# A change to a kernel

A Trainium2 kernel in raw Bass. Each change is traced through the code before it is run; then its result is given, and at the end why.

## The inputs

From the reference program:

~~~python
D_MODEL = 1024
BATCH = 1
SEQ = 256
DEPTH = 2
CTX_LEN = 256
GRID_W = 64
N_HEADS = 8
QK_NOPE = 64
QK_ROPE = 32
QK_DIM = QK_NOPE + QK_ROPE
V_DIM = 64
Q_LORA = 384
KV_LORA = 256
ROPE_BASE = 10000.0
Q_BLOCK = 128
ATTN_W = N_HEADS * V_DIM
ATTN_SCALE = QK_DIM ** -0.5
POOL_WINDOWS = (2, 4, 8, 16)
POOL_GROUPS = 4
POOL_GC = 128
POOL_W = POOL_GROUPS * POOL_GC
FFT_GROUPS = 4
FFT_GC = 128
FFT_W = FFT_GROUPS * FFT_GC
N_BRANCH = 3
OFF_Q = 0
OFF_KV = OFF_Q + Q_LORA
OFF_KR = OFF_KV + KV_LORA
OFF_POOL = OFF_KR + QK_ROPE
OFF_FFT = OFF_POOL + POOL_W
OFF_GATE = OFF_FFT + FFT_W
IN_COLS = OFF_GATE + N_BRANCH * D_MODEL
D_FF = 2816
N_EXPERTS = 8
TOP_K = 2
D_FF_EXPERT = 2816
N_DENSE = (DEPTH + 1) // 2
N_MOE = DEPTH // 2
EPS = 1e-6
kernel_name = "hybrid_mla_pool_fourier_moe_dit"
_drawn_inputs = setup_inputs
def setup_inputs(seed: int = 0) -> dict:
    key = jax.random.key(seed)
    ks = iter(jax.random.split(key, 40))
    D = D_MODEL
    def nrm(shape, scale):
        return jax.random.normal(next(ks), shape, jnp.float32) * scale
    def gain(shape):
        return 1.0 + nrm(shape, 0.02)
    return {
        'x': nrm((BATCH, SEQ, D), 1.0),
        'c': nrm((BATCH, D), 1.0),
        'ctx': nrm((BATCH, CTX_LEN, D), 1.0),
        'c_ctx': nrm((D,), 1.0),
        'w_mod': nrm((DEPTH, D, 6 * D), 0.5 * D ** -0.5),
        'b_mod': nrm((DEPTH, 6 * D), 0.02),
        'g_norm1': gain((DEPTH, D)),
        'w_in': nrm((DEPTH, D, IN_COLS), D ** -0.5),
        'b_gate': nrm((DEPTH, N_BRANCH * D), 0.02),
        'g_q': gain((DEPTH, Q_LORA)),
        'w_uq': nrm((DEPTH, Q_LORA, N_HEADS, QK_DIM), Q_LORA ** -0.5),
        'g_kv': gain((DEPTH, KV_LORA)),
        'w_ukv': nrm((DEPTH, KV_LORA, N_HEADS, QK_NOPE + V_DIM), KV_LORA ** -0.5),
        'w_pool': nrm((DEPTH, POOL_GROUPS, POOL_GC, POOL_GC), POOL_GC ** -0.5),
        's_pool': 1.0 + nrm((DEPTH, POOL_W), 0.1),
        'w_oa': nrm((DEPTH, ATTN_W, D), ATTN_W ** -0.5),
        'w_ob': nrm((DEPTH, POOL_W, D), POOL_W ** -0.5),
        'w_oc': nrm((DEPTH, FFT_W, D), FFT_W ** -0.5),
        'w_out': nrm((DEPTH, D, D), D ** -0.5),
        'g_norm2': gain((DEPTH, D)),
        'ffn_w1': nrm((N_DENSE, D, D_FF), D ** -0.5),
        'ffn_w3': nrm((N_DENSE, D, D_FF), D ** -0.5),
        'ffn_w2': nrm((N_DENSE, D_FF, D), D_FF ** -0.5),
        'moe_router': nrm((N_MOE, D, N_EXPERTS), D ** -0.5),
        'moe_bias': nrm((N_MOE, N_EXPERTS), 0.01),
        'moe_w1': nrm((N_MOE, N_EXPERTS, D, D_FF_EXPERT), D ** -0.5),
        'moe_w3': nrm((N_MOE, N_EXPERTS, D, D_FF_EXPERT), D ** -0.5),
        'moe_w2': nrm((N_MOE, N_EXPERTS, D_FF_EXPERT, D), D_FF_EXPERT ** -0.5),
        'g_final': gain((D,)),
    }
def setup_inputs(seed=0):
    import zlib
    import numpy as np
    out = dict(_drawn_inputs(seed))
    spreads = {}
    factors = {'ctx': 3.38,
     'g_norm1': 5.706,
     'b_gate': 8.0,
     'g_q': 8.0,
     'g_kv': 8.0,
     'g_norm2': 3.626,
     'moe_bias': 3.604,
     'g_final': 2.732}
    for name, (base, spread) in spreads.items():
        noise = np.random.default_rng([zlib.crc32(name.encode()), seed]).standard_normal(out[name].shape)
        drawn = base * np.exp(spread * noise) if base else spread * noise
        out[name] = __import__('jax').numpy.asarray(drawn.astype(out[name].dtype))
    for name, factor in factors.items():
        out[name] = (out[name] * factor).astype(out[name].dtype)
    return out
~~~

## The kernel

This version passes the check below. Parts that the changes do not touch are left out, as marked.

~~~python
import concourse.bass as bass
from concourse import mybir
from concourse.alu_op_type import AluOpType as ALU
ACT = mybir.ActivationFunctionType
F32 = mybir.dt.float32
F32R = mybir.dt.float32r
I32 = mybir.dt.int32
U32 = mybir.dt.uint32
AX = mybir.AxisListType.X
P = 128
D = 1024
KD = D // P
SEQ = 256
T = 2 * SEQ
# ... lines 15 to 20 left out
Q_LORA = 384
KV_LORA = 256
KQ = Q_LORA // P
KKV = KV_LORA // P
SCALE = float(QK) ** -0.5
GROUPS = 4
PAD = 8
PW = SEQ + 2 * PAD
BRANCH_W = 512
KB = BRANCH_W // P
# ... lines 31 to 36 left out
SPLIT_BLOCKS = 16
DIRECT_BLOCKS = 8
STAGE = 11
SPLIT = 3
# ... lines 41 to 48 stand in the diff
UP_FIRST = 12
DOWN = [list(range(UP_FIRST)), list(range(UP_FIRST, NF))]
USLOTS = UP_FIRST
CW = 256
# ... lines 53 to 57 left out
LINE = 512
# ... lines 59 to 64 left out
    for layer in range(DEPTH):
# ... lines 66 to 76 left out
        self.first, self.step, at, ends = {}, {}, 0, set()
# ... lines 78 to 94 left out
    def tile(self, *key):
        return self.number[self.first[key + ("end",)]]
# ... lines 97 to 100 left out
EARLY_MODS = 2 * KD
# ... lines 102 to 124 left out
def direct_stream():
    out = []
    for layer in range(DEPTH):
        out += [("pool", layer), ("v", layer), ("head", layer, 0)]
        for h in range(HEADS):
            if h % 2 == 1 and h + 1 < HEADS:
                out.append(("head", layer, (h + 1) // 2))
            out.append(("proj", layer, h))
        out += [("proj", layer, n) for n in range(HEADS, NM // 2)]
    return out
# ... lines 135 to 141 stand in the diff
    "t_full": _ITEMS, "pT": _ITEMS, "pv": _ITEMS, "br_a": 2 * HEADS,
    "gate": KD * BRANCHES, "o_full": KD * BRANCHES, "o_used": KD * BRANCHES, "y_add": 2 * KD,
    "y_hi": KD, "y_lo": KD, "x_mix": KD,
}
# ... lines 146 to 160 left out
def load_order(walk, direct_at):
    out, seen = [], set()
    def add(item):
# ... lines 164 to 166 left out
    def tile(*key):
        for u in range(walk.first[key] // SPLIT_BLOCKS, walk.first[key + ("end",)] // SPLIT_BLOCKS + 1):
            add(("s", u))
    for layer in range(DEPTH):
# ... lines 171 to 192 left out
def build(nc, A):
# ... lines 194 to 198 left out
    class Region:
        def __init__(self, at):
            self.at = at
        def line(self):
            self.at = -(-self.at // LINE) * LINE
        def take(self, name, shape, dtype=F32):
            size = 4
            for n in shape[1:]:
                size *= n
            if size >= LINE:
                self.line()
            t = nc.alloc_sbuf_tensor_at(name, shape, dtype, offset=self.at)
            self.at = -(-(self.at + size) // 32) * 32
            assert self.at <= end, (name, self.at - end)
            return t
    fixed = Region(base)
# ... lines 215 to 219 left out
    before = fixed.take("before", [P, P])
# ... lines 221 to 223 left out
    mod = fixed.take("mod", [P, DEPTH, 2, MODS])
    b_mod = fixed.take("b_mod", [P, DEPTH, MODS])
    gains = fixed.take("gains", [P, 2 * DEPTH + 1, KD])
    coef = fixed.take("coef", [P, 2 * DEPTH, 2, KD])
    b_gate = fixed.take("b_gate", [P, DEPTH, BRANCHES * KD])
    half_b = fixed.take("half_b", [P, DEPTH, BRANCHES * KD])
    s_pool = fixed.take("s_pool", [P, DEPTH, GROUPS])
    g_q = fixed.take("g_q", [P, DEPTH, KQ])
    g_kv = fixed.take("g_kv", [P, DEPTH, KKV])
    router = fixed.take("router", [P, KD, EXPERTS])
# ... lines 234 to 239 stand in the diff
    stage = dense.take("stage", [P, DENSE_STAGE, SPLIT_BLOCKS * P])
    whi = dense.take("whi", [P, DENSE_SPLIT, SPLIT_BLOCKS, P], F32R)
    wlo = dense.take("wlo", [P, DENSE_SPLIT, SPLIT_BLOCKS, P], F32R)
    wlo_last = dense.at - SPLIT_BLOCKS * P * 4
    dw_at = dense.at
    dw = dense.take("dw", [P, DIRECT, DIRECT_BLOCKS, P])
    gw_at = dense.at
    gw = dense.take("gw", [P, 2, D])
    crow_at = dense.at
    crow = dense.take("crow", [P, 2, D])
    aside = Region(gw_at)
    qT = aside.take("qT", [P, 2, T])
    prob = aside.take("prob", [P, 2, T])
    pT = aside.take("pT", [P, 2, T])
    v_a = aside.take("v_a", [P, 2, HEADS * VD])
    assert aside.at == dense.at
# ... lines 256 to 263 stand in the diff
    on_tables.line()
    rt_at = on_tables.at
    rt = on_tables.take("rt", [P, T])
    assert on_tables.at <= dense.at
    mw_a = Region(dense.at).take("mw_a", [P, EARLY_UNITS // 2, 2, GC])
    h_hi = dense.take("h_hi", [P, KD, T], F32R)
    h_lo_at = dense.at
    h_lo = dense.take("h_lo", [P, KD, T], F32R)
    free = dense.at
# ... lines 273 to 289 stand in the diff
    ym_hi = Region(free + KB * T * 4).take("ym_hi", [P, KD, T], F32R)
    nr = Region(free)
    var = nr.take("var", [P, T // P])
    std = nr.take("std", [P, T // P])
# ... lines 294 to 297 left out
    sq_between = Region(h_lo_at).take("sq_between", [P, 3, T])
# ... lines 299 to 355 left out
    ps = [nc.alloc_psum_tensor(f"ps{b}", [P, 512], F32) for b in range(8)]
# ... lines 357 to 360 left out
    def S(name):
        if name not in sems:
            sems[name] = nc.alloc_semaphore(name)
        return sems[name]
# ... lines 365 to 373 left out
    def c0(layer):
        return 0 if layer == 0 else SEQ
    def streams(layer):
        return (0, 1) if layer == 0 else (1,)
    def tile_c0(layer, j):
        return 0 if TILES[j] in ("kv0", "kv1", "kr") else c0(layer)
# ... lines 380 to 394 left out
    def earlier(name, layer):
        return FIRST_LAYER[name] if layer else 0
# ... lines 397 to 402 left out
    def nth(tag):
        return [t for t, _ in norms].index(tag)
# ... lines 405 to 414 left out
    TABLES = 8
# ... lines 416 to 421 left out
    def _(sp):
# ... lines 423 to 427 left out
        tables = [
# ... lines 429 to 459 left out
        for at, (kind, n) in enumerate(load_order(walk, direct_at)):
# ... lines 461 to 492 left out
    def _(act):
# ... lines 494 to 516 left out
        def root(tag, first):
            n = T - first
            act.wait_ge(S("norm_var"), nth(tag) + 1)
            act.activation(std[:, 0:n // P], var[:, 0:n // P], ACT.Sqrt).then_inc(S("norm_std"), 1)
        def norm(tag, first):
# ... lines 522 to 534 left out
            def hi(k):
                act.wait_ge(S("norm_hf"), scaled(tag, k))
                if shared(tag, k):
                    act.wait_ge(S("norm_hf2"), KD // 2 * nth(tag) + k // 2 + 1)
                act.activation(h_hi[:, k, first:T], hslot(k, n), ACT.Copy).then_inc(S("norm_hhi"), 1)
            if tag == "n1_0":
                act.wait_ge(S("first_coef"), 2)
            else:
                act.wait_ge(S("norm_coef"), 2 * nth(tag) + 2)
            for k in range(KD):
# ... lines 545 to 550 left out
                act.wait_ge(S("norm_nt"), KD * nth(tag) + k + 1)
                if k >= slots:
                    act.wait_ge(S("norm_hlo"), KD * nth(tag) + k - slots + 1)
# ... lines 554 to 560 left out
        def row_copy(g):
            act.wait_ge(S("mod_rows"), g + 1)
            act.activation(m_rows[:, g * GC:(g + 1) * GC], ps[2 + g][:, :], ACT.Copy).then_inc(S("m_rows"), 1)
# ... lines 564 to 568 left out
        for layer in range(DEPTH):
            lc = c0(layer)
# ... lines 571 to 580 left out
            for j, name in enumerate(TILES):
                split_hi(walk.units_up_to("in", layer, j) + 1)
                if name == "kr":
                    continue
                a = tile_c0(layer, j)
                act.wait_ge(S("walked"), walk.tile("in", layer, j))
                src = ps[j % 2][:, 0:T - a]
                if name.startswith("kv"):
                    dst = pkv[:, int(name[2]), a:T]
# ... lines 590 to 596 stand in the diff
                    dst = pool_in[:, int(name[4]), a // SEQ:2, PAD:PAD + SEQ]
                    src = src.rearrange("p (s t) -> p s t", t=SEQ)
                act.activation(dst, src, ACT.Copy).then_inc(S("in_evac"), 1)
                if name == "q2":
                    for i in range(KKV + KQ):
                        s0 = 0 if i < KKV else lc
                        if i == 0:
                            act.wait_ge(S("in_evac"), earlier("in_evac", layer) + 5)
                        if i >= 2:
# ... lines 606 to 621 stand in the diff
                               scale=s_pool[:, layer, g:g + 1]).then_inc(S("br_b"), 1)
            def query_rows(h):
                act.wait_ge(S("qk_full"), qk_full(layer, "q", h))
                at = head_at(h)[0]
                act.activation(qT[at:at + NOPE, h % 2, lc:T], ps[7][at:at + NOPE, 0:T - lc], ACT.Copy).then_inc(S("qk_rows"), 1)
            def key_rows(h):
                act.wait_ge(S("qk_full"), qk_full(layer, "k", h))
                if h < 2:
                    act.wait_ge(S("kr"), earlier("kr", layer) + 6)
                at = head_at(h)[0]
                act.activation(kT[at:at + NOPE, h % 2, :], ps[7][at:at + NOPE, :], ACT.Copy).then_inc(S("qk_rows"), 1)
            for t in range(T // P):
# ... lines 634 to 636 left out
                act.activation(v_rows(t), ps[2 + t % 2][:, :], ACT.Copy).then_inc(S("v_sb"), 1)
            todo = items(layer)
# ... lines 639 to 647 left out
            def probs_t(n):
# ... lines 649 to 652 left out
                act.activation(pT[:, n % 2, 0:keys], ps[4 + n % 2][:, 0:keys], ACT.Copy).then_inc(S("pT"), 1)
# ... lines 654 to 681 left out
            def merged_hi(j):
                act.wait_ge(S("y_add"), earlier("y_add", layer) + KD + j + 1)
                act.activation(ym_hi[:, j, lc:T], yacc[:, j, lc:T], ACT.Copy, scale=0.5).then_inc(S("y_hi"), 1)
# ... lines 685 to 695 left out
            if layer == 0:
                def hidden_hi(i):
# ... lines 698 to 700 left out
                    act.activation(u_hi[:, i % USLOTS, :], fu[:, i % 2, :], ACT.Copy).then_inc(S("u_hi"), 1)
                for half, ks in enumerate(DOWN):
                    for i in ks:
                        split_hi(walk.units_up_to("upu", i) + 1)
                        act.wait_ge(S("walked"), walk.tile("upg", i))
                        if i == 0:
                            act.wait_ge(S("norm_hlo"), KD * nth("n2_0") + KD)
# ... lines 708 to 716 left out
        for n in range(4):
            act.wait_ge(S("ht_full"), n + 1)
            act.activation(htok_hi[:, n % 2, n // 2 * 512:n // 2 * 512 + 512], ps[n % 3][:, :], ACT.Copy).then_inc(S("htok_hi"), 1)
        act.sem_inc(S("e_used"), SPLIT)
        def experts(p):
            used = S("e_used")
            def hi(v0, w):
                act.wait_ge(S(f"e_in{w % STAGE}"), passed("e_in", p) + v0 * 16 + 16 * (w // STAGE + 1))
                act.wait_ge(used, passed("e_used", p) + v0 * STAGE + (w + 1))
                act.activation(ehi[:, w % SPLIT, :], estage[:, w % STAGE, :], ACT.Copy).then_inc(S("e_hi_done"), 1)
            def gathered_rows(e, x):
                for f in range(2):
                    act.wait_ge(S("ga_full"), passed("ga_full", p) + e * 2 + (2 * x + f + 1))
                    act.activation(xrow[:, f * 512:f * 512 + 512], ps[5 + f][:, :], ACT.Copy).then_inc(S("xrow"), 1)
# ... lines 731 to 801 left out
        def last_rows_hi(tag):
            act.wait_ge(S("e_used"), SPLIT + MOE_UNITS)
            slot = w_slot[:, (EXPERTS - 1) % 2:(EXPERTS - 1) % 2 + 1]
# ... lines 805 to 817 left out
    def _(dve):
# ... lines 819 to 843 left out
        def norm(tag, first):
# ... lines 845 to 856 left out
            def lo(k):
                dve.wait_ge(S("norm_hhi"), KD * nth(tag) + k + 1)
                dve.tensor_tensor(h_lo[:, k, first:T], hslot(k, n), h_hi[:, k, first:T], ALU.subtract)\
                    .then_inc(S("norm_hlo"), 1)
            layer, i = int(tag[3]), int(tag[1]) - 1
            def second_half(k):
                if k >= 4:
                    dve.wait_ge(S("norm_hlo"), KD * nth(tag) + k - 3)
                dve.wait_ge(S("norm_nt"), KD * nth(tag) + k + 1)
                dve.tensor_scalar(hslot(k, n)[:, SEQ:T], nt[:, k % 2, SEQ:T], coef[:, 2 * layer + i, 1, k:k + 1],
                                  mod[:, layer, 1, 3 * i * KD + k:3 * i * KD + k + 1], ALU.mult, ALU.add).then_inc(S("norm_hf2"), 1)
            for k in range(KD):
# ... lines 869 to 873 left out
                if k >= 2:
                    dve.wait_ge(S("norm_hf"), scaled(tag, k - 2))
                    if shared(tag, k):
                        dve.wait_ge(S("norm_hf2"), KD // 2 * nth(tag) + (k - 1) // 2)
                dve.tensor_tensor(nt[:, k % 2, 0:n], xT[:, k, first:T], ps[6][:, 0:n], ALU.mult).then_inc(S("norm_nt"), 1)
# ... lines 879 to 895 left out
        def early_mods(half):
            dve.wait_ge(S("mod_turned"), 2 * half + 2)
            cols = slice(GT * half, GT * half + GT)
            rows = ps[7][:, 0:2 * EARLY_MODS].rearrange("p (i j s) -> p i j s", s=2, i=2)
            bias = b_mod[:, 0, 0:EARLY_MODS].rearrange("p (i j) -> p i j", i=2)
            for s in (0, 1):
                to = mod[:, 0, s, 0:EARLY_MODS].rearrange("p (i j) -> p i j", i=2)
                dve.tensor_tensor(to[:, :, cols], rows[:, :, cols, s], bias[:, :, cols], ALU.add).then_inc(S("mods"), 1)
            dve.wait_ge(S("mods"), 2 * half + 2)
            for s in (0, 1):
                dve.scalar_tensor_tensor(coef[:, 0, s, cols], mod[:, 0, s, KD + GT * half:KD + GT * half + GT], 1.0, gains[:, 0, cols],
                                         ALU.add, ALU.mult).then_inc(S("norm_coef" if half else "first_coef"), 1)
        def mods(layer, first, last):
            dve.wait_ge(S("mod_unit"), unit[0])
            for s in (0, 1):
                upto = min(last, 2 * KD) if layer == 1 and s == 0 else last
                dve.tensor_tensor(mod[:, layer, s, first:upto], mod[:, layer, s, first:upto], b_mod[:, layer, first:upto],
                                  ALU.add).then_inc(S("mods"), 1)
        unit = [0]
        def cond_rows(times):
            dve.wait_ge(S("crow_t"), times)
            dve.scalar_tensor_tensor(crow[:, :, :], crow[:, :, :], 1.0, gw[:, :, :], ALU.add, ALU.mult).then_inc(S("crow"), 1)
            dve.wait_ge(S("crow"), times)
        def mod_units(*key):
            for _ in range(mod_plan().get(key, 0)):
                u = unit[0]
                dve.wait_ge(S(f"mod_in{u % 2}"), 16 * (u // 2 + 1))
                rows = gw[:, u % 2, :]
# ... lines 924 to 926 left out
                for s in mod_streams(layer, j):
                    dst = rows if s == 1 else junk[key[0]][:, :]
# ... lines 929 to 936 left out
        dve.tensor_scalar(cond_t[:, :, :], cond[:, :, :], 0.5, None, ALU.mult).then_inc(S("cond"), 1)
# ... lines 938 to 942 left out
        dve.tensor_reduce(pick[:, :], ident[:, :].rearrange("p (j q) -> p q j", q=TILE_W)[:, 0:2, :], AX, ALU.add).then_inc(S("cond"), 1)
# ... lines 944 to 947 left out
        dve.tensor_scalar(half_b[:, :, :], b_gate[:, :, :], 0.5, None, ALU.mult).then_inc(S("half_b"), 1)
        early_mods(0)
        for layer in range(DEPTH):
            lc = c0(layer)
# ... lines 952 to 954 left out
            for j, name in enumerate(TILES):
                split_lo(walk.units_up_to("in", layer, j) + 1)
                if name == "kr":
                    dve.wait_ge(S("walked"), walk.tile("in", layer, j))
                    dve.wait_ge(S("tables"), 16 * TABLES)
                    for to, frm, slot in ((64, 64, 0), (64, 96, 1), (0, 0, 1), (0, 32, 0)):
                        dve.tensor_tensor(kT[to:to + ROPE, slot, :], ps[j % 2][frm:frm + ROPE, :], rope[frm:frm + ROPE, :], ALU.mult)\
                            .then_inc(S("kr"), 1)
                    for to, slot in ((64, 0), (0, 1)):
# ... lines 964 to 983 stand in the diff
                        if i in (0, KKV):
                            dve.wait_ge(S("lrstd"), earlier("lrstd", layer) + (1 if i == 0 else 2))
                        dve.scalar_tensor_tensor(rows, rows, gain, lstd[:, 0 if i < KKV else 1, s0:T], ALU.mult, ALU.mult)\
                            .then_inc(S("lnorm"), 1)
# ... lines 988 to 1001 stand in the diff
                dve.wait_ge(S("qk_full"), qk_full(layer, "q", h))
                to = head_at(h)[1]
                dve.tensor_tensor(qT[to:to + ROPE, h % 2, lc:T], ps[7][to:to + ROPE, 0:T - lc], rope[to:to + ROPE, lc:T], ALU.mult)\
# ... lines 1005 to 1007 left out
                dve.tensor_tensor(rt[to:to + ROPE, lc:T], ps[7][to + ROPE:to + 2 * ROPE, 0:T - lc], rope[to + ROPE:to + 2 * ROPE, lc:T], ALU.mult)\
# ... lines 1009 to 1026 left out
            def head_out(h):
                dve.wait_ge(S("pv"), earlier("pv", layer) + per * (h + 1))
                if h == 0:
                    dve.wait_ge(S("pool_full"), earlier("pool_full", layer) + GROUPS)
                at = h % 2 * 64
                rows = br[at:at + 64, 0, h // 2, lc:T].rearrange("p (a x t) -> p a x t", x=2, t=P)
                for x in range(2):
                    dve.tensor_copy(rows[:, :, x, :], ps[6][64 * x:64 * x + 64, lc // 2:SEQ].rearrange("p (a t) -> p a t", t=P)).then_inc(S("br_a"), 1)
# ... lines 1035 to 1178 left out
        def experts(p):
# ... lines 1180 to 1191 left out
            def gathered_lo(e, x):
                for f in range(2):
                    dve.wait_ge(S("xg_hi"), passed("xg_hi", p) + e * 2 + (2 * x + f + 1))
                    dve.tensor_tensor(xg_lo[:, x % 2, 4 * f:4 * f + 4, :], ps[5 + f][:, :].rearrange("p (k s) -> p k s", s=SLOTS),
                                      xg_hi[:, x % 2, 4 * f:4 * f + 4, :], ALU.subtract).then_inc(S("xg_lo"), 1)
            def hidden_lo(c_, pc):
                dve.wait_ge(S("ehT_hi"), passed("ehT_hi", p) + c_ + (pc + 1))
                dve.tensor_tensor(ehT_lo[:, pc % 2, :, :], ps[2][:, pc % 2 * 256:pc % 2 * 256 + 256].rearrange("p (b s) -> p b s", s=SLOTS),
                                  ehT_hi[:, pc % 2, :, :], ALU.subtract).then_inc(S("ehT_lo"), 1)
            def rows_lo(e, x):
                slot = w_slot[:, (x - 1) % 2:(x - 1) % 2 + 1]
                dve.wait_ge(S("w_slot"), passed("w_slot", p) + e + x)
                for f in range(2):
                    dve.wait_ge(S("y_hi_e"), passed("y_hi_e", p) + e * 2 + (2 * x + f - 1))
                    dve.scalar_tensor_tensor(y_rows[:, 4 + 2 * f:6 + 2 * f, 0:SEQ], ps[3 + f][:, :].rearrange("p (a c) -> p a c", a=2), slot,
                                             y_rows[:, 2 * f:2 * f + 2, 0:SEQ], ALU.mult, ALU.subtract).then_inc(S("y_lo_e"), 1)
            def add_rows(e, x, k4):
                dve.wait_ge(S("sc_full"), passed("sc_full", p) + e * 4 + (4 * x + k4 + 1))
                for i in range(2):
                    kk = 2 * k4 + i
                    dve.scalar_tensor_tensor(xT[:, kk, SEQ:T], ps[5 + k4 % 2][:, i * SEQ:(i + 1) * SEQ],
                                             mod[:, 1, 1, 5 * KD + kk:5 * KD + kk + 1], xT[:, kk, SEQ:T],
                                             ALU.mult, ALU.add).then_inc(S("x_add"), 1)
            def expert(e, v0, c_, x):
                for w, cc, c, kind in expert_steps(x):
# ... lines 1217 to 1224 left out
                    if kind == "gb":
                        dve.wait_ge(S("et"), passed("et", p) + c_ + (cc + 1))
                        dve.tensor_tensor(eu[:, cc % 2, :], et[:, cc % 2, :], ps[cc % 2][:, CW:2 * CW], ALU.mult).then_inc(S("eu"), 1)
# ... lines 1228 to 1261 left out
        def last_rows_lo(tag):
            slot = w_slot[:, (EXPERTS - 1) % 2:(EXPERTS - 1) % 2 + 1]
            for f in range(2):
                dve.wait_ge(S(f"{tag}_hi"), f + 1)
                dve.scalar_tensor_tensor(y_rows[:, 4 + 2 * f:6 + 2 * f, 0:SEQ], ps[3 + f][:, :].rearrange("p (a c) -> p a c", a=2), slot,
                                         y_rows[:, 2 * f:2 * f + 2, 0:SEQ], ALU.mult, ALU.subtract).then_inc(S(f"{tag}_lo"), 1)
        def last_adds(tag):
            for k4 in range(KD // 2):
                dve.wait_ge(S(f"{tag}_sc"), k4 + 1)
                for i in range(2):
                    kk = 2 * k4 + i
                    dve.scalar_tensor_tensor(xT[:, kk, SEQ:T], ps[5 + k4 % 2][:, i * SEQ:(i + 1) * SEQ],
                                             mod[:, 1, 1, 5 * KD + kk:5 * KD + kk + 1], xT[:, kk, SEQ:T],
                                             ALU.mult, ALU.add).then_inc(S(f"{tag}_add"), 1)
# ... lines 1276 to 1285 left out
    def _(pool):
        def load_mods(first, last):
            for u in range(first, last):
                if u >= 2:
# ... lines 1290 to 1314 stand in the diff
                    reach = 1 << a
                    start = (2 << a) - 1
                    dst = win[:, a % 2, s0:2, :]
                    step(pool.tensor_tensor(dst[:, :, start:PW], src[:, :, start:PW], src[:, :, start - reach:PW - reach], ALU.add))
                    src = dst
                at = PAD + (1 << g) - 1
# ... lines 1321 to 1330 stand in the diff
                pool.dma_start(gw[:, :, :], A["cond_rows"]).then_inc(S("cond_rows2"), 16)
                pool.wait_ge(S("crow"), 2)
                load_mods(before_windows, len(MOD_TILES))
    @block.tensor
    def _(pe):
        at = [0]
# ... lines 1337 to 1378 left out
        def added_squares(tag, first):
            pe.wait_ge(S("norm_add"), added(tag, KD - 2))
            sum_squares(tag, first, 0, True, False)
            pe.wait_ge(S("norm_sq"), KD * nth(tag) + KD)
            sum_squares(tag, first, KD - 1, False, True).then_inc(S("norm_ss"), 1)
        def everywhere(tag, first):
            pe.wait_ge(S("norm_diag"), nth(tag) + 1)
# ... lines 1386 to 1402 left out
        for layer in range(DEPTH):
            lc = c0(layer)
            for j, name in enumerate(TILES):
                a = tile_c0(layer, j)
                if j >= 2:
                    if TILES[j - 2] == "kr":
# ... lines 1409 to 1414 stand in the diff
                    if layer == 0 and j == 0 and k == KD // 2:
                        keep_clock(2, 6)
                        early_rows(3)
                        early_turn(2)
                        early_turn(3)
                        keep_clock(2, 12)
                    if j == 0:
# ... lines 1422 to 1428 stand in the diff
                        pe.wait_ge(S("lsq"), earlier("lsq", layer) + i + 1)
                        pe.matmul(ps[6 if i < KKV else 2][:, s0:T], ones[:, :], lsq[:, i % 2, s0:T], start=first, stop=last)\
                            .then_inc(S("lss"), 1)
            pe.wait_ge(S("tables"), 16 * TABLES)
            if layer == 1:
                pe.wait_ge(S("tables_again"), 16 * 3)
            todo = [(s, g) for s in streams(layer) for g in range(GROUPS)]
# ... lines 1436 to 1477 stand in the diff
                    else:
                        pe.wait_ge(S("qk_rows"), qk_rows(layer, "q", h - 1))
                        pe.wait_ge(S("q_rope"), earlier("q_rope", layer) + 3 * h)
                for i in range(KQ):
                    ins = pe.matmul(ps[7][:, 0:T - lc], dw[:, slot, 4 * (h % 2) + i, :], pq[:, i, lc:T], start=(i == 0), stop=(i == KQ - 1))
                ins.then_inc(S("qk_full"), 1)
            def keys_of(h):
                slot = direct_unit(("head", layer, h // 2))
# ... lines 1486 to 1490 left out
            pe.wait_ge(S("lnorm"), earlier("lnorm", layer) + KKV + KQ)
            queries(0)
            slot = direct_unit(("v", layer))
            pe.wait_ge(S("fg"), earlier("fg", layer) + len(todo))
# ... lines 1495 to 1503 left out
            def scores(n):
                h, q, keys = todo_a[n]
                rows = head_at(h)[2]
                if n % per == 0:
                    pe.wait_ge(S("qk_rows"), qk_rows(layer, "k" if h % 2 == 0 else "q", h))
                    pe.wait_ge(S("q_rope"), earlier("q_rope", layer) + 3 * h + 3)
                    pe.wait_ge(S("kr"), earlier("kr", layer) + 6)
# ... lines 1511 to 1518 left out
            def turn(n):
                _, _, keys = todo_a[n]
                pe.wait_ge(S("pn"), earlier("pn", layer) + n + 1)
                if n < 2:
                    pe.wait_ge(S("br_b"), earlier("br_b", layer) + GROUPS)
# ... lines 1524 to 1541 left out
            def gate_half(m, half):
                if half == 0:
                    if m == 0:
                        pe.wait_ge(S("in_evac"), earlier("in_evac", layer) + NT - 1)
# ... lines 1546 to 1549 left out
            def branch(m):
                b = MERGE[m][1]
                slot = direct_unit(("proj", layer, m // 2))
                if m == 0:
                    pe.wait_ge(S("br_b"), earlier("br_b", layer) + GROUPS)
# ... lines 1555 to 1637 left out
        def rows_by_token(fills):
            for n in fills:
                part, f, t = n // 4, n // 2 % 2, n % 2
# ... lines 1641 to 1646 left out
                src = (h_hi, h_lo)[part][:, :, :].bitcast(F32)
# ... lines 1648 to 1820 left out
        def last_squares(k):
            pe.wait_ge(S("norm_sq"), KD * nth("fin") + k + 1)
# ... lines 1823 to 1839 left out
def _constants():
# ... lines 1841 to 1846 left out
    cos, sin = np.cos(ang), np.sin(ang)
    rope = np.zeros((P, T), np.float32)
    for r in range(ROPE):
        axis, second, f = r // 16, r // 8 % 2, r % 8
        rope[NOPE + r, 0:SEQ] = 1.0
        rope[NOPE + r, SEQ:T] = cos[:, axis, f]
        rope[QK + r, SEQ:T] = sin[:, axis, f] if second else -sin[:, axis, f]
    rope[0:NOPE] = rope[NOPE:P]
    c = np.arange(P)
# ... lines 1856 to 1863 stand in the diff
        right = w - 1 - left
        inv_n[:, g, :] = 1.0 / (np.minimum(t + right + 1, SEQ) - np.maximum(t - left, 0))
    out = {
        "ones": np.ones((P, P)), "ident": np.eye(P), "iota": np.tile(np.arange(P), (P, 1)),
        "before": np.triu(np.ones((P, P)), 1), "rope": rope, "dft_c": dft_c, "dft_l": dft_l, "inv_n": inv_n,
    }
    return {k: np.ascontiguousarray(v, dtype=np.float32) for k, v in out.items()}
def layout(i):
    import numpy as np
# ... lines 1873 to 1881 left out
    def tile_columns(layer, name):
        w = i["w_in"][layer]
        g = int(name[-1]) if name[-1].isdigit() else 0
        if name == "kr":
            kr = w[:, off_kr:off_pool]
            return np.concatenate([kr, kr[:, partner], kr, kr[:, partner]], axis=1)
        at = {"kv": off_kv, "q": 0, "fft": off_fft, "pool": off_pool}[name[:-1]] + g * P
        return w[:, at:at + P]
    split = []
    for key, _ in split_stream():
# ... lines 1892 to 1894 left out
        elif kind == "gate":
            j, br = MERGE[key[2]]
# ... lines 1897 to 1914 left out
        kind, layer = key[0], key[1]
# ... lines 1916 to 1944 left out
    at = np.arange(EXPERTS * CHUNKS)
# ... lines 1946 to 1973 left out
~~~

## The check

Each version is built for the chip and then run in the instruction-level simulator with its race detector on. The run must end, and the outputs must be finite and agree with the reference within bounds. A version can fail by a data race, a semaphore race, a deadlock, NaN or inf, wrong values, a read of memory that it has not written, or a refusal by the build. The simulator fills memory that was never written with NaN and refuses most reads of bytes that still belong to an earlier tile. The race detector takes semaphore waits and drains, with what follows from them, as order. Queue order serves between TensorE's matmuls and transposes, except in the row-tile case below; on another engine it does not order a compute instruction's write after an earlier compute instruction's read, whatever the distance. It also counts as data races, when nothing orders them, two engines on one PSUM bank and 32-partition quadrant, reads included; two matmuls from different row tiles of one tiling mode into one bank and quadrant; and two Pool instructions in which different Q7 cores both read or both write the same 16 partitions, the cores being counted from each operand's start partition. A wait on an engine's compute instruction covers its earlier compute instructions. Most reads of SBUF or PSUM bytes last written under another tensor's name are refused, padding included.

## Change 1, to the kernel above

~~~diff
--- before.py
+++ after.py
@@ -41,8 +41,13 @@
 DIRECT = 3
 DENSE_STAGE = 3
 DENSE_SPLIT = 2
-TILES = ["kv0", "kv1", "kr", "q0", "q1", "q2"] + [f"fft{g}" for g in range(GROUPS)] + [f"pool{g}" for g in range(GROUPS)]
+TILES = ["kv0", "kv1", "kr", "q0", "q1", "q2"] + [f"pool{g}" for g in range(GROUPS)] + [f"fft{g}" for g in range(GROUPS)]
 NT = len(TILES)
+FIRST_FFT = TILES.index("fft0")
+LSS_AT, LVAR_AT, LRSTD_AT, LNORM_AT = 6, 7, (8, 11), (10, 12)
+HALF = SEQ // 2
+EVEN = HALF + 1
+FG = 4
 MERGE = [(j, b) for j in range(KD) for b in (1, 2)] + [(j, 0) for j in range(KD)]
 NM = len(MERGE)
 BESIDE = 2 * KD
@@ -135,7 +140,7 @@
 _ITEMS = HEADS * T // P
 FIRST_LAYER = {
     "in_evac": NT - 1, "kr": 6, "zeros": 2, "lsq": KKV + KQ, "lss": KKV + KQ, "lvar": 2, "lstd": 2, "lrstd": 2, "lnorm": KKV + KQ,
-    "fa_full": 2 * GROUPS, "fg": 2 * GROUPS, "fb_full": 2 * GROUPS, "br_c": 2 * GROUPS,
+    "fold": 2 * GROUPS, "fa_full": 2 * GROUPS, "fg": 2 * GROUPS, "fb_full": 2 * GROUPS, "br_f": 3 * GROUPS, "br_c": GROUPS,
     "pads": 1, "win": sum(g + 3 for g in range(GROUPS)), "mixed": GROUPS, "pool_full": GROUPS, "br_b": GROUPS,
     "v_full": T // P, "v_sb": T // P, "qk_full": 3 * HEADS // 2, "qk_rows": 2 * HEADS, "q_rope": 3 * HEADS,
     "s_full": _ITEMS, "max": _ITEMS, "neg_max": _ITEMS, "prob": _ITEMS, "rden": _ITEMS, "pn": _ITEMS,
@@ -234,6 +239,7 @@
     r_bias = fixed.take("r_bias", [P, EXPERTS])
     stat = fixed.take("stat", [P, 4, 4])
     warm = fixed.take("warm", [P, 2])
+    zed = fixed.take("zed", [P, 2 * GROUPS])
     fixed.line()
     phase = fixed.at
     dense = Region(phase)
@@ -256,8 +262,9 @@
     rope = dense.take("rope", [P, T])
     tables_at = dense.at
     dft_c = dense.take("dft_c", [P, 2 * P])
-    dft_l = dense.take("dft_l", [P, 2, 2, SEQ])
+    dft_l = dense.take("dft_l", [P, 2 * SEQ])
     inv_n = dense.take("inv_n", [P, GROUPS, SEQ])
+    dense.at = tables_at + 18 * LINE
     on_tables = Region(tables_at)
     gate = on_tables.take("gate", [P, T])
     gm = on_tables.take("gm", [P, T])
@@ -273,17 +280,16 @@
     mixer = Region(free)
     br_at = mixer.at
     br = mixer.take("br", [P, BRANCHES, KB, T])
-    fg = Region(free + KB * T * 4).take("fg", [P, 2, 2 * SEQ])
+    fg = Region(free + KB * T * 4).take("fg", [P, FG, 2 * P])
     pkv = mixer.take("pkv", [P, KKV, T])
     pq = mixer.take("pq", [P, KQ, T])
     kT = mixer.take("kT", [P, 2, T])
     mixer.line()
     early = Region(mixer.at)
-    pf = mixer.take("pf", [P, GROUPS, T])
+    pf = mixer.take("pf", [P, 2, GROUPS, 2, HALF])
     pool_in_at = mixer.at + 96
     pool_in = mixer.take("pool_in", [P, GROUPS, 2, PW])
     win = mixer.take("win", [P, 2, 2, PW])
-    mixed = br
     v_b = early.take("v_b", [P, 2, HEADS * VD])
     ym_lo = Region(early.at).take("ym_lo", [P, KD, T], F32R)
     yacc = early.take("yacc", [P, KD, T])
@@ -590,7 +596,9 @@
                 elif name.startswith("q"):
                     dst = pq[:, int(name[1]), a:T]
                 elif name.startswith("fft"):
-                    dst = pf[:, int(name[3]), a:T]
+                    src = src.rearrange("p (s t) -> p s t", t=SEQ)
+                    act.activation(pf[:, 0, int(name[3]), a // SEQ:2, 0], src[:, :, 0], ACT.Copy)
+                    dst, src = pf[:, 1, int(name[3]), a // SEQ:2, :], src[:, :, HALF:SEQ]
                 else:
                     if name == "pool0":
                         act.wait_ge(S("pads"), earlier("pads", layer) + 1)
@@ -606,16 +614,16 @@
                             act.wait_ge(S("lss"), earlier("lss", layer) + i - 1)
                         rows = pkv[:, i, :] if i < KKV else pq[:, i - KKV, s0:T]
                         act.activation(lsq[:, i % 2, s0:T], rows, ACT.Square).then_inc(S("lsq"), 1)
-                if name == "fft1":
+                if j == LVAR_AT:
                     for i in range(2):
                         act.wait_ge(S("lvar"), earlier("lvar", layer) + i + 1)
                         s0 = (0, lc)[i]
                         act.activation(lstd[:, i, s0:T], lstd[:, i, s0:T], ACT.Sqrt).then_inc(S("lstd"), 1)
             for n in range(GROUPS * len(streams(layer))):
                 act.wait_ge(S("fa_full"), earlier("fa_full", layer) + n + 1)
-                if n >= 2:
-                    act.wait_ge(S("fb_full"), earlier("fb_full", layer) + n - 1)
-                act.activation(fg[:, n % 2, :], ps[2 + n % 2][:, :], ACT.Copy).then_inc(S("fg"), 1)
+                if n >= FG:
+                    act.wait_ge(S("fb_full"), earlier("fb_full", layer) + n - FG + 1)
+                act.activation(fg[:, n % FG, :], ps[2 + n % FG // 2][:, n % 2 * 256:n % 2 * 256 + 256], ACT.Copy).then_inc(S("fg"), 1)
             for g in range(GROUPS):
                 act.wait_ge(S("pool_full"), earlier("pool_full", layer) + g + 1)
                 act.activation(br[:, 1, g, lc:T], ps[4 + g % 2][:, 0:T - lc], ACT.Copy,
@@ -964,20 +972,28 @@
                         dve.wait_ge(S("kr"), earlier("kr", layer) + (2 if to else 4))
                         dve.tensor_tensor(kT[to:to + ROPE, slot, :], kT[to:to + ROPE, 0, :], kT[to:to + ROPE, 1, :], ALU.add)\
                             .then_inc(S("kr"), 1)
-                if name == "fft1":
+                if j == LVAR_AT:
                     for i, width in enumerate((KV_LORA, Q_LORA)):
                         s0 = (0, lc)[i]
                         dve.wait_ge(S("lss"), earlier("lss", layer) + (KKV, KKV + KQ)[i])
                         dve.tensor_scalar(lstd[:, i, s0:T], ps[(6, 2)[i]][:, s0:T], 1.0 / width, EPS, ALU.mult, ALU.add)\
                             .then_inc(S("lvar"), 1)
-                if name in ("fft2", "pool1"):
-                    i = 0 if name == "fft2" else 1
+                if j in LRSTD_AT:
+                    i = LRSTD_AT.index(j)
                     s0 = (0, lc)[i]
                     dve.wait_ge(S("lstd"), earlier("lstd", layer) + i + 1)
                     dve.reciprocal(lstd[:, i, s0:T], lstd[:, i, s0:T]).then_inc(S("lrstd"), 1)
-                if name in ("pool0", "pool2"):
+                if name.startswith("fft"):
+                    g = int(name[3])
+                    dve.wait_ge(S("in_evac"), earlier("in_evac", layer) + 5 + GROUPS + g + 1)
+                    rows = ps[j % 2][:, 0:T - lc].rearrange("p (s t) -> p s t", t=SEQ)[:, :, HALF - 1:0:-1]
+                    late = pf[:, 1, g, lc // SEQ:2, 1:HALF]
+                    dve.tensor_tensor(pf[:, 0, g, lc // SEQ:2, 1:HALF], rows, late, ALU.add).then_inc(S("fold"), 1)
+                    dve.wait_ge(S("fold"), earlier("fold", layer) + 2 * g + 1)
+                    dve.tensor_tensor(late, rows, late, ALU.subtract).then_inc(S("fold"), 1)
+                if j in LNORM_AT:
                     dve.wait_ge(S("in_evac"), earlier("in_evac", layer) + 5)
-                    for i in range(KKV) if name == "pool0" else range(KKV, KKV + KQ):
+                    for i in range(KKV) if j == LNORM_AT[0] else range(KKV, KKV + KQ):
                         s0 = 0 if i < KKV else lc
                         rows = pkv[:, i, :] if i < KKV else pq[:, i - KKV, s0:T]
                         gain = g_kv[:, layer, i:i + 1] if i < KKV else g_q[:, layer, i - KKV:i - KKV + 1]
@@ -988,14 +1004,24 @@
                 mod_units("in", layer, j)
             if layer == 0:
                 mods(0, FLUSH_TILES[0], FLUSH_TILES[1])
-            n = 0
-            for s in streams(layer):
-                for g in range(GROUPS):
-                    dve.wait_ge(S("fb_full"), earlier("fb_full", layer) + n + 1)
-                    if n == 0:
-                        dve.wait_ge(S("lnorm"), earlier("lnorm", layer) + KKV + KQ)
-                    dve.tensor_copy(br[:, 2, g, s * SEQ:(s + 1) * SEQ], ps[4 + n % 2][:, 0:SEQ]).then_inc(S("br_c"), 1)
-                    n += 1
+            dve.wait_ge(S("z_full"), layer + 1)
+            dve.tensor_copy(zed[:, 0:GROUPS * len(streams(layer))], ps[7][:, 0:GROUPS * len(streams(layer))]).then_inc(S("zed"), 1)
+            dve.wait_ge(S("zed"), layer + 1)
+            dve.wait_ge(S("lnorm"), earlier("lnorm", layer) + KKV + KQ)
+            todo_f = [(s, g) for s in streams(layer) for g in range(0, GROUPS, 2)]
+            for n, (s, g) in enumerate(todo_f):
+                dve.wait_ge(S("fb_full"), earlier("fb_full", layer) + 2 * n + 2)
+                both = ps[4 + n % 2][:, :].rearrange("p (x k) -> p x k", x=2)
+                at = s * SEQ
+                for x in range(2):
+                    z = (g + x) * len(streams(layer)) + s - streams(layer)[0]
+                    dve.scalar_tensor_tensor(br[:, 2, g + x, at:at + EVEN], dft_l[:, SEQ:SEQ + EVEN], zed[:, z:z + 1], both[:, x, 0:EVEN],
+                                             ALU.mult, ALU.add).then_inc(S("br_f"), 1)
+                rows = br[:, 2, g:g + 2, at:at + SEQ]
+                dve.wait_ge(S("br_f"), earlier("br_f", layer) + 3 * n + 2)
+                dve.tensor_tensor(rows[:, :, SEQ - 1:HALF:-1], rows[:, :, 1:HALF], both[:, :, EVEN:SEQ], ALU.add).then_inc(S("br_f"), 1)
+                dve.wait_ge(S("br_f"), earlier("br_f", layer) + 3 * n + 3)
+                dve.tensor_tensor(rows[:, :, 1:HALF], rows[:, :, 1:HALF], both[:, :, EVEN:SEQ], ALU.subtract).then_inc(S("br_c"), 1)
             todo = items(layer)
             per = len(todo) // HEADS
             def head_rope(h):
@@ -1290,25 +1316,27 @@
                     pool.wait_ge(S("mod_unit"), u - 1)
                 pool.dma_start(gw[:, u % 2, :], A["mods"][u]).then_inc(S(f"mod_in{u % 2}"), 16)
         before_windows = flush_units(0)
+        loads_at = {0: (0, 5), 1: (5, 7), 2: (7, before_windows)}
         for layer in range(DEPTH):
             s0 = streams(layer)[0]
-            lc = c0(layer)
+            pool.wait_ge(S("norm_hlo"), KD * nth(f"n1_{layer}") + KD)
+            pool.memset(pool_in[:, :, :, :], 0.0).then_inc(S("pads"), 1)
             if layer == 0:
                 pool.wait_ge(S(f"early_in{EARLY_GROUPS - 1}"), 16 * GROUP_UNITS)
                 pool.wait_ge(S("crow"), 1)
-                load_mods(0, before_windows)
-            pool.wait_ge(S("norm_hlo"), KD * nth(f"n1_{layer}") + KD)
-            pool.memset(pool_in[:, :, :, :], 0.0).then_inc(S("pads"), 1)
             n = [0]
             def step(ins):
                 n[0] += 1
                 ins.then_inc(S("win"), 1)
                 pool.wait_ge(S("win"), earlier("win", layer) + n[0])
-            pool.wait_ge(S("tables"), 16 * TABLES)
-            if layer == 1:
-                pool.wait_ge(S("tables_again"), 16 * 3)
             for g in range(GROUPS):
-                pool.wait_ge(S("in_evac"), earlier("in_evac", layer) + 5 + GROUPS + g + 1)
+                if layer == 0 and g in loads_at:
+                    load_mods(*loads_at[g])
+                if g == 0:
+                    pool.wait_ge(S("tables"), 16 * TABLES)
+                    if layer == 1:
+                        pool.wait_ge(S("tables_again"), 16 * 3)
+                pool.wait_ge(S("in_evac"), earlier("in_evac", layer) + 5 + g + 1)
                 rows = pool_in[:, g, s0:2, :]
                 src = rows
                 for a in range(g + 1):
@@ -1321,10 +1349,8 @@
                 dst = win[:, (g + 1) % 2, s0:2, 0:SEQ]
                 for s in range(s0, 2):
                     step(pool.tensor_tensor(win[:, (g + 1) % 2, s, 0:SEQ], win[:, g % 2, s, at:at + SEQ], inv_n[:, g, :], ALU.mult))
-                if g == 0:
-                    pool.wait_ge(S("lnorm"), earlier("lnorm", layer) + KKV + KQ)
-                pool.tensor_tensor(mixed[:, 0, g, lc:T].rearrange("p (s t) -> p s t", t=SEQ), dst, rows[:, :, PAD:PAD + SEQ], ALU.subtract)\
-                    .then_inc(S("mixed"), 1)
+                middle = rows[:, :, PAD:PAD + SEQ]
+                pool.tensor_tensor(middle, dst, middle, ALU.subtract).then_inc(S("mixed"), 1)
                 pool.wait_ge(S("mixed"), earlier("mixed", layer) + g + 1)
             if layer == 0:
                 pool.wait_ge(S("br_a"), 2 * HEADS)
@@ -1409,6 +1435,8 @@
                         pe.wait_ge(S("kr"), earlier("kr", layer) + 4)
                     else:
                         pe.wait_ge(S("in_evac"), earlier("in_evac", layer) + j - 1 - (1 if j - 2 > 2 else 0))
+                        if j - 2 >= FIRST_FFT:
+                            pe.wait_ge(S("fold"), earlier("fold", layer) + 2 * (j - 2 - FIRST_FFT + 1))
                 for k in range(KD):
                     if layer == 0 and j == 0 and k == KD // 4:
                         early_rows(2)
@@ -1422,7 +1450,7 @@
                         pe.wait_ge(S("norm_hlo"), KD * nth(f"n1_{layer}") + k + 1)
                     for jj in {0: (0, 1), 1: ()}.get(j, (j,)):
                         block_passes(ps[jj % 2][:, 0:T - a], ("in", layer, jj), k, h_hi[:, k, a:T], h_lo[:, k, a:T], k == 0, k == KD - 1)
-                if name == "fft0":
+                if j == LSS_AT:
                     for i in range(KKV + KQ):
                         s0 = 0 if i < KKV else lc
                         first, last = i in (0, KKV), i in (KKV - 1, KKV + KQ - 1)
@@ -1436,42 +1464,48 @@
             def channels(n):
                 s, g = todo[n]
                 if n == 0:
-                    pe.wait_ge(S("in_evac"), earlier("in_evac", layer) + 5 + GROUPS)
                     pe.wait_ge(S("lvar"), earlier("lvar", layer) + 2)
-                if n >= 2:
-                    pe.wait_ge(S("fg"), earlier("fg", layer) + n - 1)
-                for t in range(2):
-                    c = s * SEQ + t * P
-                    ins = pe.matmul(ps[2 + n % 2][:, t * 256:t * 256 + 256], pf[:, g, c:c + P], dft_c[:, :], start=True, stop=True)
+                if n < GROUPS:
+                    pe.wait_ge(S("in_evac"), earlier("in_evac", layer) + 5 + GROUPS + g + 1)
+                    pe.wait_ge(S("fold"), earlier("fold", layer) + 2 * (g + 1))
+                if n >= FG:
+                    pe.wait_ge(S("fg"), earlier("fg", layer) + n - FG + 1)
+                for part in range(2):
+                    at = n % 2 * 256 + part * P
+                    ins = pe.matmul(ps[2 + n % FG // 2][:, at:at + P], pf[:, part, g, s, :], dft_c[:, part * P:(part + 1) * P], start=True, stop=True)
                 ins.then_inc(S("fa_full"), 1)
+            def middle_token():
+                n = GROUPS * len(streams(layer))
+                pe.matmul(ps[7][:, 0:n], dft_c[:, 0:P], pf[:, 1, :, streams(layer)[0]:2, 0], start=True, stop=True).then_inc(S("z_full"), 1)
             def tokens(n):
                 pe.wait_ge(S("fg"), earlier("fg", layer) + n + 1)
-                if n >= 2:
-                    pe.wait_ge(S("br_c"), earlier("br_c", layer) + n - 1)
-                for t in range(2):
-                    for part in range(2):
-                        c = t * 256 + part * P
-                        ins = pe.matmul(ps[4 + n % 2][:, 0:SEQ], fg[:, n % 2, c:c + P], dft_l[:, t, part, :],
-                                        start=(t == 0 and part == 0), stop=(t == 1 and part == 1))
-                ins.then_inc(S("fb_full"), 1)
-            channels(0)
+                if n >= 4 and n % 2 == 0:
+                    pe.wait_ge(S("br_c"), earlier("br_c", layer) + n // 2 - 1)
+                o = ps[4 + n // 2 % 2][:, n % 2 * 256:n % 2 * 256 + 256]
+                pe.matmul(o[:, 0:EVEN], fg[:, n % FG, 0:P], dft_l[:, 0:EVEN], start=True, stop=True)
+                pe.matmul(o[:, EVEN:SEQ], fg[:, n % FG, P:2 * P], dft_l[:, EVEN:SEQ], start=True, stop=True).then_inc(S("fb_full"), 1)
+            for n in range(FG - 1):
+                channels(n)
             for n in range(len(todo)):
-                if n + 1 < len(todo):
-                    channels(n + 1)
+                if n + FG - 1 < len(todo):
+                    channels(n + FG - 1)
+                if n == 0:
+                    middle_token()
                 tokens(n)
             slot = direct_unit(("pool", layer))
             for g in range(GROUPS):
                 pe.wait_ge(S("mixed"), earlier("mixed", layer) + g + 1)
                 if g < 2:
-                    pe.wait_ge(S("br_c"), earlier("br_c", layer) + len(todo))
+                    pe.wait_ge(S("br_c"), earlier("br_c", layer) + len(todo) // 2)
                 else:
                     pe.wait_ge(S("br_b"), earlier("br_b", layer) + g - 1)
-                pe.matmul(ps[4 + g % 2][:, 0:T - lc], dw[:, slot, g, :], mixed[:, 0, g, lc:T], start=True, stop=True)\
+                pe.matmul(ps[4 + g % 2][:, 0:T - lc], dw[:, slot, g, :], pool_in[:, g, lc // SEQ:2, PAD:PAD + SEQ], start=True, stop=True)\
                     .then_inc(S("pool_full"), 1)
             def queries(h):
                 slot = direct_unit(("head", layer, h // 2))
                 if h == 0:
                     pe.wait_ge(S("mods"), 6)
+                    pe.wait_ge(S("zed"), layer + 1)
                 else:
                     if h % 2 == 1:
                         pe.wait_ge(S("qk_rows"), qk_rows(layer, "k", h))
@@ -1856,8 +1890,8 @@
     a = 2 * np.pi * np.outer(c, c) / P
     dft_c = np.concatenate([np.cos(a), np.sin(a)], axis=1) / np.sqrt(P)
     b = 2 * np.pi * np.outer(t, t) / SEQ
-    dft_l = np.stack([np.cos(b), -np.sin(b)], axis=1) / np.sqrt(SEQ)
-    dft_l = dft_l.reshape(2, P, 2, SEQ).transpose(1, 0, 2, 3)
+    back = np.append(0, np.arange(HALF - 1, 0, -1))
+    dft_l = np.concatenate([np.cos(b)[back, :EVEN], np.sin(b)[back, 1:HALF], np.tile(np.cos(np.pi * t), (HALF, 1))], axis=1) / np.sqrt(SEQ)
     inv_n = np.zeros((P, GROUPS, SEQ), np.float32)
     for g, w in enumerate((2, 4, 8, 16)):
         left = w // 2
~~~

### Trace

1. The diff, hunk by hunk.
- Constants: pool tiles move before fft tiles; HALF=128, EVEN=129, FG=4, and positions LSS_AT to LNORM_AT are added.
- FIRST_LAYER: `fold` 8, `br_f` 12, `br_c` 4.
- SBUF: `zed` is new, `dft_l` becomes [P,512], `dense.at` is set by hand, `fg` is [P,4,256], `pf` is [P,2,4,2,128], and `mixed` goes.
- ACT: the fft evacuation is split in two, lvar is keyed by j, and the `fg` copies read quarter slots of ps2/ps3.
- DVE: positions by j, the fold, then `zed`, `br_f` and `br_c` from ps4/ps5.
- Pool: the memset moves earlier, mod loads are interleaved, and the result is written in place into `pool_in`.
- PE: `fold` waits, `channels` into ps2/ps3, `middle_token` into ps7, `tokens` into ps4/ps5, pool matmul from `pool_in`, and a `zed` wait in `queries`.
- Host: a folded `dft_l`.

2. Sizes. The old tables are 1024 + 4096 + 4096 = 9216 bytes, which is 18*512. The new ones are 1024 + 2048 + 4096 = 7168, and `dense.at = tables_at + 18 * LINE` restores the old end. `pf` is 2*4*2*128*4 = 8192, as before. `fg` is 4*256*4 = 4096, as before. `zed` adds 32 bytes. Space closes.

3. Is the folding algebra right? ACT writes pf[0][0] = x[0] and pf[1][0:128] = x[128..255]. `HALF - 1:0:-1` reads x[127..1], so entry i holds x[128-i] and meets x[128+i]: sum into pf[0], difference into pf[1]. `back` is 0,127,...,1, matching entry i to token 128-i. Row 0 of the sine part is sin 0, so x[128] is cancelled there. The cosine part lacks x[128], which `zed` times cos(pi k) adds. Columns number 129 + 127 + 256 = 512. Output 256-k takes even plus odd, and output k even minus odd, matching cos*cos - sin*sin. `SEQ - 1:HALF:-1` has 127 entries, as `1:HALF` has. The values close.

4. Fold order. The first ACT write has no increment, but the second, later on ACT, increments `in_evac`, and a wait on it covers the earlier one. DVE waits for 5+4+g+1, which is 10 for fft0: seven tiles other than fft0 and kr would leave kv0, kv1, q0-q2 (5), pool (4), then fft0, so 10 is right. The subtraction waits for fold 2g+1. PE, two tiles later, waits for fold 2*(j-2-10+1): at j=12 that is 2. Tiles 12 and 13 are the last. It closes.

5. Is ps2 free for `channels(0)`? DVE's lvar reads ps2 for the q statistics, and `channels(0)` waits for lvar 2. That closes the earlier content of ps2.

6. Now the new slots of ps2 and ps3. PE writes `ps[2 + n % FG // 2][:, at:at + P]` with `at = n % 2 * 256 + part * P`. For n=0 that is ps2 columns 0-255, for n=1 ps2 columns 256-511, for n=2 and 3 the two halves of ps3. The old form gave n=0 all of ps2 and n=1 all of ps3, so consecutive groups used different banks.

7. Does anything hold ACT's copy of group 0 until group 1 has been written? ACT does `act.wait_ge(S("fa_full"), earlier(...) + n + 1)`: at n=0 in layer 0 the value is 1. It then reads ps2[:,0:256]. `channels(0)` raises fa_full to 1. PE runs `for n in range(FG - 1): channels(n)`, so `channels(1)` follows at once. Its waits are in_evac 11 and fold 4; `n >= FG` is false, so there is no `fg` wait. ACT reads ps2 while PE writes ps2 columns 256-511, all 128 partitions on both sides.

8. Could the in_evac or fold waits supply the order? All of ACT's in_evac increments precede its `fg` loop on its queue, so they say nothing about the `fg` copy. `fold` comes from DVE, which does not wait for `fg` there. The first PE wait on `fg` is in `tokens(0)`, after channels(0) to channels(3). In the other direction ACT waits for fa_full 1, not 2. Nothing orders the two accesses. The Trainium skill's PSUM page says disjoint columns of one bank and quadrant still collide when TensorE writes and ScalarE reads.

9. The same at later trips. n=2 and n=3 share ps3: ACT's copy 2 waits only for fa_full 3 while `channels(3)` writes the other half. n=4 waits for fg 1, then writes ps2[:,0:256] while copy 1 may still read ps2[:,256:512], since that copy needs only fa_full 2. n=7 waits for fg 4 and writes ps3 with copy 4 complete, so copies of 0 to 3 are done. Layer 1 repeats the first two cases with n=0 to 3.

10. Contrast ps4/ps5. DVE waits for fb_full 2n+2, so both halves are written before any read. `tokens(4)` waits for br_c 1, `tokens(6)` for br_c 2; each br_c is DVE's last read of the pair. This bank sharing closes, unlike that of ps2/ps3.

11. `middle_token` comes after `channels(3)`, whose waits cover all four g. Its ps7 target was last read in layer 0 by `early_mods`, which precedes the folds on DVE provided the second call is before the tile loop; that call is in left-out lines. `queries(0)` waits for zed. DVE's `br_f` waits for zed and for lnorm, and the second and third operations wait on 3n+2 and 3n+3. Each takes one PSUM input.

12. Pool. In-place `middle` is read and written by one instruction at equal addresses, ordered after the windows by `step`. PE waits for `mixed`. Could splitting the mod loads deadlock? Pool issues loads 0-4, then waits for pool0's evacuation, while DVE consumes units per `mod_plan`, which is left out. The printed lines cannot show a cycle.

13. Weighing: the values, space and counters hold. The one firm fault is ps2/ps3, where ACT reads one half of a bank while PE writes the other with no semaphore between them. It is met in layer 0 at the first `fg` copy, on every schedule in terms of order. The forecast is a PSUM bank conflict reported as a data race.

Verdict before the run: it fails with a data race (chance of passing: 4 in 100).

### Result

The version failed with a data race.

~~~text
PsumBankConflict: PSUM bank conflict (core 0): Activation READ(ps2) and the earlier PE WRITE(ps2) both use PSUM bank 2, partitions 0-31, and nothing orders them: the earlier instruction is PE instruction #474 and engine Activation is only synchronized with PE instructions through #472.
Prior Instruction I-9777 :  PE Matmult out=[dt.float32@ps2_set+384:[[512, 128], [1, 128]]] in=[dt.float32@dft_c_83_set+128:[[256, 128], [1, 128]], dt.float32@pf_97_set+1280:[[2048, 128], [1, 128]]] start_tensor_calc=True stop_tensor_calc=True tile_size=(128, 128) tile_position=(0, 0)  update:S[fa_full]++1
Current Instruction I-1793 : ACT Activation wait:S[fa_full]>=1 out=[dt.float32@fg_93_set:[[1024, 128], [1, 256]]] in=[dt.float32@ps2_set:[[512, 128], [1, 256]], 0, 1, 0] func=ActivationFunctionType.Copy  update:S[fg]++1
~~~

## Trying a fix

Steps 7 to 9 found this. The message shows `channels(1)`, PE #474, writing ps2 from column 384, while the `fg` copy waits only for `fa_full` 1, which covers #472. Both directions need pair counts. `middle_token` likewise lacks the ps7 wait of `queries(0)`.

~~~diff
--- before.py
+++ after.py
@@ -621,5 +621,5 @@
                         act.activation(lstd[:, i, s0:T], lstd[:, i, s0:T], ACT.Sqrt).then_inc(S("lstd"), 1)
             for n in range(GROUPS * len(streams(layer))):
-                act.wait_ge(S("fa_full"), earlier("fa_full", layer) + n + 1)
+                act.wait_ge(S("fa_full"), earlier("fa_full", layer) + n + 2 - n % 2)
                 if n >= FG:
                     act.wait_ge(S("fb_full"), earlier("fb_full", layer) + n - FG + 1)
@@ -1470,5 +1470,5 @@
                     pe.wait_ge(S("fold"), earlier("fold", layer) + 2 * (g + 1))
                 if n >= FG:
-                    pe.wait_ge(S("fg"), earlier("fg", layer) + n - FG + 1)
+                    pe.wait_ge(S("fg"), earlier("fg", layer) + n - FG + 2 - n % 2)
                 for part in range(2):
                     at = n % 2 * 256 + part * P
@@ -1476,4 +1476,5 @@
                 ins.then_inc(S("fa_full"), 1)
             def middle_token():
+                pe.wait_ge(S("mods"), 6)
                 n = GROUPS * len(streams(layer))
                 pe.matmul(ps[7][:, 0:n], dft_c[:, 0:P], pf[:, 1, :, streams(layer)[0]:2, 0], start=True, stop=True).then_inc(S("z_full"), 1)
~~~

Copies now wait for 2, 2, 4, 4, 6, 6, 8, 8 in `fa_full`, and channels 4 to 7 for 2, 2, 4, 4 in `fg`, so each bank alternates whole. Three channels lead, hence `tokens(n)` never needs an unwritten pair. The `mods` wait comes before `zed` on DVE and adds no printed cycle. Left-out users of ps7 and the interleaved mod loads remain the risk; passing is likely. Chance of passing: 77 in 100.

The patched version passed the check.

The pass confirms that pair counts in both directions cure the `ps2`/`ps3` fault; the patched version was not run on a chip. Given up is the overlap of a copy with the writing of its pair's second group. The `mods` wait in `middle_token` is a guess at left-out users of ps7: the pass proves neither its need nor its effect. The printed lines show no further place to mend.

## Why change 1 failed

The rule is the check's: two engines on one bank and quadrant need an order, even at disjoint columns. Before the change a group filled a whole bank, the next used the other, and a refill waited for the copy of n-2.

A chip would be at risk too (not run): the PSUM skill page reports `PSUM_COLLISION` for such an overlap, and that colliding reads mostly return wrong data.

The trace in hindsight. Steps 6 to 8 decided it, and the message confirms their pair. Step 4 is false in "seven tiles other than fft0 and kr": the count is nine (five of kv and q, four of pool), though its wait value 10 is right. Step 9 is false in "with copy 4 complete": counted from zero as in that step, `fg` at 4 covers copies 0 to 3 only. Copy 4, waiting for `fa_full` 5, could also meet the write of `channels(5)` in ps2, and copy 6, waiting for `fa_full` 7, that of `channels(7)` in ps3. The failing run reached the first pair only; the patched version orders the later ones as well and passes. Step 11 rested on left-out lines for `early_mods`, and the patched version, which adds a wait there, does not settle whether its order sufficed. Step 12 left the order of the mod loads open; the patched version leaves those loads as they were and does not deadlock.

To carry over. When a change packs two produced groups into column halves of one PSUM bank and another engine reads them, check every read against every write in the same bank and quadrant: either the read's wait covers the write, or the write waits for the read. Pair counts are one way to do this. Disjoint columns give no protection.
